# A change to a kernel

A Trainium2 kernel in raw Bass. Each change is traced through the code before it is run; then its result is given, and at the end why.

## The inputs

From the reference program:

~~~python
D_MODEL = 1024
BATCH = 1
SEQ = 512
DEPTH = 1
CTX_LEN = 256
GRID_W = 64
N_MOD = 6
ADA_SCALE = 0.5
LN_EPS = 1e-5
DN_ALPHA = (2 * DEPTH) ** 0.25
DN_BETA = (8 * DEPTH) ** -0.25
SSD_HEADS = 8
SSD_HEAD_DIM = 64
SSD_INNER = SSD_HEADS * SSD_HEAD_DIM
SSD_GROUPS = 2
SSD_STATE = 128
SSD_CONV = 3
SSD_CHUNK = 128
SSD_XBC = SSD_INNER + 2 * SSD_GROUPS * SSD_STATE
RWKV_HEADS = 4
RWKV_HEAD_DIM = 64
RWKV_WIDTH = RWKV_HEADS * RWKV_HEAD_DIM
RWKV_DECAY_LORA = 64
RWKV_ICLR_LORA = 64
RWKV_GATE_LORA = 128
RWKV_COLS = 3 * RWKV_WIDTH + 2 * RWKV_DECAY_LORA + 2 * RWKV_ICLR_LORA + RWKV_GATE_LORA
RWKV_LNX_EPS = 64e-5
GLA_HEADS = 4
GLA_KEY_DIM = 32
GLA_VAL_DIM = 64
GLA_K_WIDTH = GLA_HEADS * GLA_KEY_DIM
GLA_V_WIDTH = GLA_HEADS * GLA_VAL_DIM
GLA_GATE_LORA = 16
GLA_GATE_NORMALIZER = 16.0
GLA_CHUNK = 16
MIX_WIDTH = SSD_INNER + RWKV_WIDTH + GLA_V_WIDTH
N_EXPERTS = 64
TOP_K = 8
N_GROUPS = 8
TOPK_GROUPS = 4
EXPERT_DIM = 256
SHARED_DIM = 256
ROUTED_SCALE = 2.5
def setup_inputs(seed=0):
    out = dict(first_inputs(seed))
    for name, value in second_inputs(seed + 1).items():
        if name != "x":
            out[name + "_2"] = value
    return out
def setup_inputs(seed=0):
    import zlib
    import numpy as np
    out = dict(_drawn_inputs(seed))
    spreads = {}
    factors = {'ssd_conv_b': 3.512,
     'ssd_d': 3.195,
     'rwkv_w2': 3.695,
     'rwkv_a0': 6.4,
     'rwkv_kk': 2.67,
     'rwkv_lnx_w': 3.084,
     'rwkv_lnx_b': 4.662,
     'gla_norm_w': 2.88,
     'g_subln_2': 3.53,
     'g_ffn_2': 2.874,
     'g_final_2': 2.796}
    for name, (base, spread) in spreads.items():
        noise = np.random.default_rng([zlib.crc32(name.encode()), seed]).standard_normal(out[name].shape)
        drawn = base * np.exp(spread * noise) if base else spread * noise
        out[name] = jnp.asarray(drawn.astype(out[name].dtype))
    for name, factor in factors.items():
        out[name] = (out[name] * factor).astype(out[name].dtype)
    return out
~~~

## The kernel

This version passes the check below. Parts that the changes do not touch are left out, as marked.

~~~python
import numpy as np
import concourse.bass as bass
from concourse import mybir
from contextlib import ExitStack
F32 = mybir.dt.float32
I32 = mybir.dt.int32
ALU = mybir.AluOpType
ACT = mybir.ActivationFunctionType
AX = mybir.AxisListType
D = 1024
NIN = 3504
E05 = float(np.exp(-0.5))
ALPHA = float(2 ** 0.25)
def _const_mats():
    i = np.arange(128)
    s, t = i[:, None], i[None, :]
    m = {}
    for d in range(2):
        le = (s <= t) if d == 0 else (s >= t)
        lt = (s < t) if d == 0 else (s > t)
        gt = (s > t) if d == 0 else (s < t)
        b64 = s // 64 == t // 64
# ... lines 23 to 41 left out
    m["bd"] = s // 32 == np.arange(256)[None, :] // 64
    m["sw64"] = (s // 64 == t // 64) & ((s % 64 + 32) % 64 == t % 64)
    m["sw32"] = (s // 32 == t // 32) & ((s % 32 + 16) % 32 == t % 32)
    r0 = np.zeros((128, 128))
    r0[0] = 1
    m["row0"] = r0
    out, at, parts = {}, 0, []
# ... lines 49 to 54 left out
def _rope_tables():
    out = []
    for dim in (64, 32):
        half = dim // 2
        inv = 10000.0 ** (-np.arange(0, dim, 2, dtype=np.float32) / np.float32(dim))
        ang = np.arange(512, dtype=np.float32)[:, None] * inv.astype(np.float32)[None, :]
        c, s = np.cos(ang).T, np.sin(ang).T
        p = np.arange(128) % dim
        out.append(c[p % half])
        out.append(np.where((p < half)[:, None], -s[p % half], s[p % half]))
    return np.ascontiguousarray(np.stack(out, 1).astype(np.float32))
COLS = [("conv_w", 24), ("conv_b", 8), ("mu", 36), ("a0", 4), ("kk", 2), ("ka", 2), ("rk", 2),
        ("lnw", 2), ("lnb", 2), ("c", 8), ("cc", 8), ("g_mix", 16), ("g_ffn", 16), ("g_sub", 2),
        ("gla_w", 2), ("ssd_w", 4)]
ROWS = [("dtb", 16), ("alog", 16), ("ssd_d", 8), ("w0", 512), ("gb", 256), ("ln1w", 1024), ("ln1b", 1024),
        ("ln2w", 1024), ("ln2b", 1024), ("rb", 64), ("gfin", 1024), ("lam", 512)]
def _offsets(items):
    o, at = {}, 0
    for n, w in items:
        o[n] = (at, w)
        at += w
    return o, at
CO, CN = _offsets(COLS)
RO, RN = _offsets(ROWS)
class Queues:
    def __init__(self, nc, ctx):
        self.nc, self.ctx = nc, ctx
        self.q = {e: [] for e in ("pe", "act", "dve", "pool", "sp")}
        self.sem = {e: ctx.enter_context(nc.semaphore("s_" + e)) for e in ("pe", "act", "dve", "pool")}
        self.n = {e: 0 for e in self.sem}
        self.seen = {e: {} for e in self.q}
        self.dsem = [ctx.enter_context(nc.semaphore(f"s_dma{i}")) for i in range(48)]
        self.dn = [0] * 48
        self.dnext = 0
    def wait(self, e, *toks):
        for t in toks:
            if t is None:
                continue
            if isinstance(t, list):
                self.wait(e, *t)
                continue
            name, s, v = t
            if self.seen[e].get(name, 0) >= v:
                continue
            self.seen[e][name] = v
            self.q[e].append(lambda eng, s=s, v=v: eng.wait_ge(s, v))
    def op(self, e, fn, *toks, chain=None):
        self.wait(e, *toks)
        if (e != "pe" if chain is None else chain) and self.n[e]:
            self.wait(e, (e, self.sem[e], self.n[e]))
        self.n[e] += 1
        s = self.sem[e]
        self.q[e].append(lambda eng: fn(eng).then_inc(s, 1))
        return (e, s, self.n[e])
    def last(self, e):
        return (e, self.sem[e], self.n[e]) if self.n[e] else None
    def all(self):
        return [self.last(e) for e in self.sem]
    def dma(self, e, fn, *toks):
        i = self.dnext
        self.dnext = (i + 1) % 48
        s = self.dsem[i]
        if self.dn[i]:
            self.wait(e, (f"d{i}", s, self.dn[i]))
        self.wait(e, *toks)
        self.dn[i] += 16
        self.q[e].append(lambda eng: fn(eng).then_inc(s, 16))
        return (f"d{i}", s, self.dn[i])
    def barrier(self, engines=("pe", "act", "dve", "pool")):
        toks = self.all()
        for e in engines:
            self.wait(e, *toks)
    def emit(self):
        block = self.ctx.enter_context(self.nc.Block())
        for e, deco in (("sp", block.sync), ("act", block.scalar), ("dve", block.vector),
                        ("pool", block.gpsimd), ("pe", block.tensor)):
            lst = self.q[e]
            def body(eng, lst=lst):
                for f in lst:
                    f(eng)
            deco(body)
def run(*gens):
    gens = list(gens)
    while gens:
        for g in list(gens):
            try:
                next(g)
            except StopIteration:
                gens.remove(g)
class Ring:
    def __init__(self, K, buf, size):
        self.K, self.buf, self.size, self.pos, self.live = K, buf, size, 0, []
    def take(self, n):
        if self.pos + n > self.size:
            self.pos = 0
        a, b = self.pos, self.pos + n
        self.pos = b
        over = [x for x in self.live if x[0] < b and a < x[1]]
        self.live = [x for x in self.live if not (x[0] < b and a < x[1])]
        ent = [a, b, None]
        self.live.append(ent)
        for x in over:
            assert x[2] is not None, "ring slot still in use"
        return ent, self.buf[:, a:b], [x[2] for x in over]
    def load(self, srcs, n):
        ent, ap, over = self.take(n)
        toks = []
        for o, w, a, src in srcs:
            dst = ap[:, o:o + w]
            if a:
                dst = dst.rearrange("p (a b) -> p a b", a=a)
            toks.append(self.K.dma("sp", lambda e, dst=dst, src=src: e.dma_start(dst, src), over))
        return ent, ap, toks
def build(nc, A, out, DBG=None):
    ctx = ExitStack()
    with ctx:
        _program(nc, ctx, A, out, DBG)
def _program(nc, ctx, A, out, DBG):
    K = Queues(nc, ctx)
    op = K.op
    cmap, _ = _const_mats()
    def sb(name, shape, dt=F32, c=ctx):
        return c.enter_context(nc.sbuf_tensor(name, shape, dt))
    banks = [ctx.enter_context(nc.psum_tensor(f"ps{i}", [128, 512], F32)) for i in range(8)]
    free = [(b, None) for b in banks]
    def bank():
        b, tok = free.pop(0)
        K.wait("pe", tok)
        return b
    def give(b, *toks):
        free.append((b, list(toks)))
    def mm(o, l, r, *toks, start=True, stop=True, after=False):
        return op("pe", lambda e: e.matmul(o, l, r, start=start, stop=stop), *toks, chain=after)
    def tr(o, i, idn, *toks):
        return op("pe", lambda e: e.transpose(o, i, idn), *toks)
    def tt(o, a, b, alu, *toks, e="dve"):
        return op(e, lambda g: g.tensor_tensor(o, a, b, alu), *toks)
    def ts(o, a, s1, s2, o1, o2, *toks, e="dve"):
        if s2 is None:
            return op(e, lambda g: g.tensor_scalar(o, a, s1, None, o1), *toks)
        return op(e, lambda g: g.tensor_scalar(o, a, s1, s2, o1, o2), *toks)
    def stt(o, a, s, b, o1, o2, *toks):
        return op("dve", lambda g: g.scalar_tensor_tensor(out=o, in0=a, scalar=s, in1=b, op0=o1, op1=o2), *toks)
    def act(o, i, f, *toks, bias=None, scale=1.0, accum=None):
        kw = {"scale": scale}
        if bias is not None:
            kw["bias"] = bias
        if accum is not None:
            kw["accum_out"] = accum
        return op("act", lambda g: g.activation(o, i, f, **kw), *toks)
    def copy(o, i, *toks, e="dve"):
        if e == "act":
            return act(o, i, ACT.Copy, *toks)
        return op(e, lambda g: g.tensor_copy(o, i), *toks)
    def memset(o, v, *toks, e="pool"):
        return op(e, lambda g: g.memset(o, v), *toks)
    def recip(o, i, *toks):
        return op("dve", lambda g: g.reciprocal(o, i), *toks)
    def max8(o, i, *toks):
        return op("dve", lambda g: g.max(o, i), *toks)
    def strike(o, m, i, *toks):
        return op("dve", lambda g: g.match_replace(out=o, in_to_replace=m, in_values=i, imm_value=-3e38), *toks)
    def red(o, i, alu, *toks):
        return op("dve", lambda g: g.tensor_reduce(o, i, AX.X, alu), *toks)
    def dump(name, ap, *toks):
        if DBG is None or name not in DBG:
            return
        K.wait("sp", K.all())
        t = K.dma("sp", lambda e: e.dma_start(DBG[name], ap))
        for e in ("pe", "act", "dve", "pool"):
            K.wait(e, t)
    def bc(ap, n):
        return ap.unsqueeze(2).to_broadcast([ap.shape[0], ap.shape[1], n])
    def bcm(ap, n):
        return ap.unsqueeze(1).to_broadcast([ap.shape[0], n, ap.shape[1]])
    csb = sb("csb", [128, A["cst"].shape[1]])
    col = sb("col", [128, CN])
    xt = sb("xt", [128, 4, D])
    RS = 12288
    ringbuf = sb("ring", [128, RS])
    ring = Ring(K, ringbuf, RS)
# ... lines 236 to 238 left out
    def C(name):
        a, w = cmap[name]
        return csb[:, a:a + w]
    def cc(name, j=0, n=1):
        a = CO[name][0] + j
        return col[:, a:a + n]
    ident = C("ident")
    def rowload(dst, name, *toks, e="sp", j=0, n=None):
        a, w = RO[name]
        n = n or w
        src = A["rows"][:, a + j:a + j + n].partition_broadcast(128) if False else A["rows"][0:1, a + j:a + j + n].to_broadcast([128, n])
        return K.dma(e, lambda g: g.dma_start(dst, src), *toks)
    for e in ("pe", "dve", "act", "pool"):
        K.wait(e, t_cst, t_col)
    eps5 = sb("eps5", [128, 4])
    t_eps = memset(eps5[:, 0:1], 1e-5)
    memset(eps5[:, 1:2], 64e-5)
    memset(eps5[:, 2:3], 1e-6)
    t_eps = memset(eps5[:, 3:4], 1.0)
    K.wait("act", t_eps)
    EPS5, EPS64, EPS6, ONE = (eps5[:, j:j + 1] for j in range(4))
    stt6 = sb("stt6", [128, 2, 6])
    mv = sb("mv", [128, 2])
    rstd = sb("rstd", [128, 2])
    def ln_stats(src, *toks):
        for j in range(2):
            op("dve", lambda g, j=j: g.bn_stats(stt6[:, j, :], src[:, j * 512:(j + 1) * 512]), *toks)
        t = op("dve", lambda g: g.bn_aggr(mv[:, :], stt6[:, :, :]))
        t = act(rstd[:, 1:2], mv[:, 1:2], ACT.Sqrt, t, bias=EPS5)
        return recip(rstd[:, 0:1], rstd[:, 1:2], t)
    uT = sb("uT", [128, 8, 768])
    ym = uT[:, :, :].rearrange("p k t -> p (k t)")[:, 0:4096].rearrange("p (k t) -> p k t", k=8)
    modc = sb("modc", [128, 4, 8, 2])
    scv = sb("scv", [128, 8, 2])
    sig = sb("sigc", [128, 16])
    act(sig[:, 0:16], cc("c", 0, 16), ACT.Sigmoid)
    t = tt(sig[:, 0:16], sig[:, 0:16], cc("c", 0, 16), ALU.mult, K.last("act"))
    t_sc = copy(scv[:, :, :], sig[:, 0:16].rearrange("p (b k) -> p k b", b=2))
    def ada(sec, mrow, brow, g12=None):
        tb = K.dma("sp", lambda e: e.dma_start(brow[0:1, :], A["ada_b"][0:1, sec * D:(sec + 1) * D]), K.last("pe"))
        for h in range(2):
            w = sec * D + h * 512
            ent, wap, tk = ring.load([(0, 4096, 8, A["ada_w"][:, w:w + 512].rearrange("(k p) n -> p k n", p=128))], 4096)
            wv = wap.rearrange("p (k n) -> p k n", k=8)
            b = bank()
            mm(b[0:2, :], C("ones")[0:1, 0:2], brow[0:1, h * 512:(h + 1) * 512], tb, tk, t_sc, start=True, stop=False)
            for k in range(8):
                t = mm(b[0:2, :], scv[:, k, :], wv[:, k, :], start=False, stop=(k == 7))
            ent[2] = t
            t = act(mrow[0:2, h * 512:(h + 1) * 512], b[0:2, :], ACT.Copy, t, K.last("pe"))
            give(b, t)
            yield
        slot = {0: 0, 1: 1, 3: 2, 4: 3}.get(sec)
        if slot is not None:
            b = bank()
            for k in range(8):
                t = tr(b[:, 2 * k:2 * k + 2], mrow[0:2, k * 128:(k + 1) * 128], ident[0:2, 0:2], t)
            yield
            t = ts(modc[:, slot, :, :].rearrange("p k b -> p (k b)"), b[:, 0:16], 1.0 if slot in (1, 3) else 0.0, None, ALU.add, None, t)
            give(b, t)
        else:
            for h in range(2):
                b = bank()
                t = mm(b[:, :], C("row0")[0:2, :], mrow[0:2, h * 512:(h + 1) * 512], t)
                t2 = act(g12[:, 0 if sec == 2 else 1, h * 512:(h + 1) * 512], b[:, :], ACT.Copy, t)
                give(b, t2)
        yield
    with ExitStack() as s0:
# ... lines 307 to 324 left out
    xn = sb("xn", [128, 2, D], c=uctx)
    t_ctx = K.dma("sp", lambda e: e.dma_start(ctxt[:, :, :], A["ctx"].rearrange("(b p) d -> p b d", p=128)), K.all())
    t_mod = K.last("dve")
    xnt = [None, None]
    for b6 in range(6):
        src = ctxt[:, b6, :] if b6 < 2 else xt[:, b6 - 2, :]
        ln_stats(src, t_x, t_ctx)
        ts(xn[:, b6 % 2, :], src, mv[:, 0:1], rstd[:, 0:1], ALU.subtract, ALU.mult, xnt[b6 % 2])
        tn = K.last("dve")
        s = 1 if b6 < 2 else 0
        for hf in range(2):
# ... lines 336 to 354 left out
    def wload(c0, n):
        ent, wap, tk = ring.load([(0, 8 * n, 8, A["w_in"][:, c0:c0 + n].rearrange("(k p) n -> p k n", p=128))], 8 * n)
        return ent, wap.rearrange("p (k n) -> p k n", k=8), tk
    def proj_tok(wv, lo, n, b6, tk):
        b = bank()
        for k in range(8):
            t = mm(b[:, 0:n], uT[:, k, b6 * 128:(b6 + 1) * 128], wv[:, k, lo:lo + n], t_u, tk, start=(k == 0), stop=(k == 7))
        return b, t
    def proj_ch(wv, lo, n, tk, ctxtoo=True):
        b = bank()
        for k in range(8):
            t = mm(b[0:n, :], wv[:, k, lo:lo + n], uT[:, k, 256:768], t_u, tk, start=(k == 0), stop=(k == 7))
        b2 = None
        if ctxtoo:
            b2 = bank()
            for k in range(8):
                t = mm(b2[0:n, 0:256], wv[:, k, lo:lo + n], uT[:, k, 0:256], start=(k == 0), stop=(k == 7))
        return b, b2, t
    ent, wv, tk = wload(1536, 16)
# ... lines 374 to 377 left out
    ent[2] = K.last("pe")
# ... lines 379 to 381 left out
    act(sp1, sp1, ACT.Exp, scale=-1.0)
    t = act(sp1, sp1, ACT.Ln, bias=ONE)
    t_dt = stt(dtf, dtf, 0.0, sp1, ALU.max, ALU.add, t)
    ent, wv, tk = wload(0, 512)
# ... lines 386 to 389 left out
    ent[2] = K.last("pe")
    ent, wv, tk = wload(3248, 256)
# ... lines 392 to 395 left out
    ent[2] = K.last("pe")
    ent, wv, tk = wload(2832, 384)
# ... lines 398 to 401 left out
    b, b2, t = proj_ch(wv, 0, 128, tk)
    t1 = copy(gkT[:, 256:768], b[:, :], t, e="act")
    t2 = copy(gkT[:, 0:256], b2[:, 0:256], t, e="act")
    give(b, t1)
    give(b2, t2)
    ent[2] = K.last("pe")
    ent, wv, tk = wload(2704, 128)
    b, _, t = proj_ch(wv, 0, 128, tk, False)
    t1 = act(gqT[:, :], b[:, :], ACT.Copy, t, scale=32 ** -0.5)
    give(b, t1)
    ent[2] = t
    ent, wv, tk = wload(3216, 32)
    b, b2, t = proj_ch(wv, 0, 32, tk)
    t1 = copy(gdT[:, 256:768], b[0:32, :], t, e="act")
    t2 = copy(gdT[:, 0:256], b2[0:32, 0:256], t, e="act")
    give(b, t1)
    give(b2, t2)
    ent[2] = t
# ... lines 420 to 428 left out
        ent, wv, tk = wload(c0, w)
# ... lines 430 to 461 left out
        ent[2] = K.last("pe")
# ... lines 463 to 467 left out
    FW = [0, 1, 2, 3, 4, 5]
    BW = [1, 0, 5, 4, 3, 2]
    ORD = (FW, BW)
# ... lines 471 to 476 left out
    big, scr, over = ring.take(8704)
# ... lines 478 to 502 left out
        t1 = act(xst[:, u, :], b[:, :], ACT.Copy, t, K.last("dve"))
# ... lines 504 to 507 left out
        t2 = act(btk[:, u, :], b[:, 0:256], ACT.Copy, t)
# ... lines 509 to 572 left out
    seen = set()
# ... lines 574 to 604 left out
    big, scr, over = ring.take(8704)
# ... lines 606 to 618 left out
    t1 = K.dma("sp", lambda e: e.dma_start(gux[:, :], A["gux"]), K.all())
    t2 = K.dma("sp", lambda e: e.dma_start(gbr[:, :], A["rows"][0:1, RO["gb"][0]:RO["gb"][0] + 256]), K.all())
# ... lines 621 to 631 left out
    act(gf, gf, ACT.Exp, scale=-1.0)
# ... lines 633 to 635 left out
    def gla_unit(d, b6, first, s_in):
# ... lines 637 to 643 left out
        t3 = ts(cq[:, :], b[:, 0:128], 640.0, -640.0, ALU.min, ALU.max, t, K.last("act"))
        pe0 = K.last("pe")
        t2 = act(eq[:, 3, :], b[:, 384:512], ACT.Exp, t, pe0, K.last("dve"), scale=1.0 / 16)
# ... lines 647 to 657 left out
        S = Sg[:, d, :, :]
# ... lines 659 to 701 left out
    seen = set()
# ... lines 703 to 753 left out
        for lo, n_ in ((0, 512), (512, 256)):
# ... lines 755 to 761 left out
        for lo, n_ in ((0, 512), (512, 256)):
# ... lines 763 to 780 left out
    big, scr, over = ring.take(8192)
# ... lines 782 to 785 left out
    OPC = scr[:, 4096:5120].rearrange("p (a q t) -> p a q t", a=4, q=2)
    OPT = scr[:, 5120:6144].rearrange("p (a c) -> p a c", a=4)
    BV = sb("BV", [128, 256], c=s4)
    U0 = sb("U0", [128, 256], c=s4)
    TK = sb("TK", [128, 2, 128], c=s4)
    SA = sb("SA", [128, 256], c=s4)
    Hr = sb("Hr", [128, 2, 2, 64], c=s4)
    memset(Hr[:, :, :, :], 0.0, e="dve")
    def v4(x):
        return x.rearrange("p (h t) -> p h t", h=4)
    def hp(h):
        return slice(64 * (h % 2), 64 * (h % 2) + 64), h // 2
    def rw_unit(d, b6, first):
# ... lines 799 to 832 left out
        t_t = t
        def prod(i, j, msk, dst):
            b = bank()
            for h in (0, 2, 1, 3):
                ps_, q = hp(h)
                t = mm(b[:, h * 128:(h + 1) * 128], OPC[ps_, i, q, :], OPC[ps_, j, q, :], t_c, after=h == 1)
            t = tt(dst[:, :, :], v4(b[:, :]), bcm(C(msk), 4), ALU.mult, t)
            give(b, t)
            return t
# ... lines 842 to 915 left out
    seen = set()
# ... lines 917 to 925 left out
    t5 = tmp[:, 0:512]
    t6 = tmp2[:, 0:512]
    X = slice(256, 768)
# ... lines 929 to 956 left out
    K.barrier()
    s3.close()
    m1.close()
    g12 = sb("g12", [128, 2, D])
    with ExitStack() as s0:
        mrow = sb("mrow2", [2, D], c=s0)
        brow = sb("brow2", [1, D], c=s0)
        for s in (2, 3, 4, 5):
            run(ada(s, mrow, brow, g12))
        K.barrier()
    m2 = ExitStack()
    hT = sb("hT", [128, 8, 512], c=m2)
    fac = sb("fac", [128, 4, D], c=m2)
    wtok = sb("wtok", [128, 4, 64], c=m2)
    m3 = ExitStack()
    lnr = sb("lnr", [128, 4, D], c=m3)
    xn = sb("xn2", [128, 2, D], c=m3)
    rwt = sb("rwt", [128, 8, 64], c=m3)
    rb = sb("rb", [128, 64], c=m3)
    sel = sb("sel", [128, 64], c=m3)
    sco = sb("sco", [128, 64], c=m3)
    m8 = sb("m8", [128, 8, 8], c=m3)
    gs = sb("gs", [128, 32], c=m3)
    K.wait("sp", K.all())
    tl = [rowload(lnr[:, 0, :], "ln1w"), rowload(lnr[:, 1, :], "ln1b"),
          K.dma("sp", lambda e: e.dma_start(rwt[:, :, :], A["router_w"].rearrange("(k p) n -> p k n", p=128))),
          rowload(rb[:, :], "rb")]
    def out_proj(W, i, src, dst_fn):
        pass
    ents = []
    for hf in range(2):
        ent, wap, tk = ring.load([(0, 4096, 8, A["w_out"][:, hf * 512:(hf + 1) * 512].rearrange("(k p) n -> p k n", p=128))], 4096)
        wv = wap.rearrange("p (k n) -> p k n", k=8)
# ... lines 990 to 998 left out
        ent[2] = K.last("pe")
    def layer_norm(x, w, bb, *toks):
        ln_stats(x, *toks)
        ts(x, x, mv[:, 0:1], rstd[:, 0:1], ALU.subtract, ALU.mult)
        tt(x, x, w, ALU.mult, *toks)
        return tt(x, x, bb, ALU.add)
    xnt = [None, None]
    for i in range(4):
        layer_norm(xt[:, i, :], lnr[:, 0, :], lnr[:, 1, :], *tl)
        ln_stats(xt[:, i, :])
        tn = ts(xn[:, i % 2, :], xt[:, i, :], mv[:, 0:1], rstd[:, 0:1], ALU.subtract, ALU.mult, xnt[i % 2])
        for hf in range(2):
            b = bank()
            for k in range(4):
                t = tr(b[:, k * 128:(k + 1) * 128], xn[:, i % 2, (hf * 4 + k) * 128:(hf * 4 + k + 1) * 128], ident, tn)
            xnt[i % 2] = t
            for k in range(4):
                kk = hf * 4 + k
                t2 = act(hT[:, kk, i * 128:(i + 1) * 128], b[:, k * 128:(k + 1) * 128], ACT.Identity, t,
                         bias=modc[:, 2, kk, 0:1], scale=modc[:, 3, kk, 0:1])
            give(b, t2)
    t_h = K.last("act")
    dump("x1", xt[:, :, :])
    dump("hT", hT[:, :, :])
    for i in range(4):
# ... lines 1024 to 1037 left out
        tt(s3_, s3_, bc(gs[:, 24:32], 8), ALU.add)
        max8(gs[:, 8:16], sel[:, :])
        strike(sel[:, :], gs[:, 8:16], sel[:, :])
        ts(sel[:, :], sel[:, :], -2e38, None, ALU.is_lt, None)
        tt(sel[:, :], sel[:, :], sco[:, :], ALU.mult)
        red(gs[:, 0:1], sel[:, :], ALU.add)
        recip(gs[:, 1:2], gs[:, 0:1])
        ts(wtok[:, i, :], sel[:, :], gs[:, 1:2], 2.5, ALU.mult, ALU.mult)
    dump("wtok", wtok[:, :, :])
    K.barrier()
    m3.close()
    m4 = ExitStack()
    hid = sb("hid", [128, 2, 2, 512], c=m4)
    gsl = sb("gsl", [128, 2, 512], c=m4)
    hrel = [None, None]
    gi = 0
    for e in range(65):
        src = A["ew"][e] if e < 64 else A["sw"]
        ent, wap, tk = ring.load([(0, 6144, 0, src)], 6144)
        w1 = wap[:, 0:2048].rearrange("p (k n) -> p k n", k=8)
        w3 = wap[:, 2048:4096].rearrange("p (k n) -> p k n", k=8)
        w2 = wap[:, 4096:6144].rearrange("p (k n) -> p k n", k=2)
        H = hid[:, e % 2, :, :]
        for f in range(2):
            b = bank()
            for k in range(8):
                t = mm(b[:, :], w1[:, k, f * 128:(f + 1) * 128], hT[:, k, :], tk, t_h, start=(k == 0), stop=(k == 7))
            b2 = bank()
            for k in range(8):
                t2 = mm(b2[:, :], w3[:, k, f * 128:(f + 1) * 128], hT[:, k, :], start=(k == 0), stop=(k == 7))
            g = gsl[:, gi % 2, :]
            t = act(g, b[:, :], ACT.Silu, t, hrel[gi % 2])
            give(b, t)
            t = tt(H[:, f, :], g, b2[:, :], ALU.mult, t, t2)
            hrel[gi % 2] = t
            give(b2, t)
            gi += 1
        t_h2 = t
        for i in range(4):
            for n_ in range(2):
                b = bank()
                for f in range(2):
                    t = mm(b[:, :], H[:, f, i * 128:(i + 1) * 128], w2[:, f, n_ * 512:(n_ + 1) * 512], t_h2, start=(f == 0), stop=(f == 1))
                o = fac[:, i, n_ * 512:(n_ + 1) * 512]
                if e == 0:
                    t = ts(o, b[:, :], wtok[:, i, 0:1], None, ALU.mult, None, t)
                elif e < 64:
                    t = stt(o, b[:, :], wtok[:, i, e:e + 1], o, ALU.mult, ALU.add, t)
                else:
                    t = tt(o, b[:, :], o, ALU.add, t)
                give(b, t)
        ent[2] = K.last("pe")
    dump("fac", fac[:, :, :])
    K.barrier()
    m4.close()
# ... lines 1093 to 1102 left out
    m2.close()
    m6 = ExitStack()
    hT = sb("hT2", [128, 8, 512], c=m6)
    xn = sb("xn3", [128, D], c=m6)
    rope = sb("rope", [128, 4, 512], c=m6)
    t_rope = K.dma("sp", lambda e: e.dma_start(rope[:, :, :], A["rope"]), K.all())
    lamr = sb("lamr", [128, 512], c=m6)
    lms = sb("lms", [128, 8], c=m6)
# ... lines 1111 to 1122 left out
        tt(lms[:, 6 + l:7 + l], lms[:, 5:6], lms[:, 4:5], ALU.subtract, K.last("act"))
        ts(lms[:, 6 + l:7 + l], lms[:, 6 + l:7 + l], -li, None, ALU.add, None)
    def rms_rows(x, *toks):
        act(xn[:, :], x, ACT.Square, K.last("dve"), K.last("pe"), *toks, accum=mv[:, 0:1])
        act(rstd[:, 1:2], mv[:, 0:1], ACT.Sqrt, bias=EPS6, scale=1.0 / D)
        return recip(rstd[:, 0:1], rstd[:, 1:2], K.last("act"))
    def rms_T(gname, l):
        for i in range(4):
            rms_rows(xt[:, i, :])
            tn = ts(xn[:, :], xt[:, i, :], rstd[:, 0:1], None, ALU.mult, None, K.last("pe"))
            for hf in range(2):
                b = bank()
                for k in range(4):
                    t = tr(b[:, k * 128:(k + 1) * 128], xn[:, (hf * 4 + k) * 128:(hf * 4 + k + 1) * 128], ident, tn)
                for k in range(4):
                    kk = hf * 4 + k
                    t2 = act(hT[:, kk, i * 128:(i + 1) * 128], b[:, k * 128:(k + 1) * 128], ACT.Copy, t,
                             scale=cc(gname, l * 8 + kk))
                give(b, t2)
        return K.last("act")
    for l in range(2):
        t_h = rms_T("g_mix", l)
# ... lines 1145 to 1151 left out
        W2 = A["w_in_2"][l]
        def wl2(c0, n_):
            ent, wap, tk = ring.load([(0, 8 * n_, 8, W2[:, c0:c0 + n_].rearrange("(k p) n -> p k n", p=128))], 8 * n_)
            return ent, wap.rearrange("p (k n) -> p k n", k=8), tk
        rr = [None, None]
        n_ = 0
# ... lines 1158 to 1187 left out
        ent, wv, tk = wl2(3456, 8)
# ... lines 1189 to 1194 left out
        ent[2] = K.last("pe")
# ... lines 1196 to 1198 left out
        big, scr, over = ring.take(2048)
        for e in ("dve", "act", "pool"):
            K.wait(e, over)
        P = scr[:, 0:1024].rearrange("p (a b) -> p a b", a=2)
        PT = scr[:, 1024:2048].rearrange("p (a b c) -> p a b c", a=2, b=4)
        m8b = sb(f"m8b{l}", [128, 8], c=at)
        st = sb(f"st{l}", [128, 16], c=at)
        K.barrier()
        pn = 0
        def softmax(b, ns, bias, slot, k, *toks):
            p_ = P[:, slot, 0:ns]
            t = stt(p_, b[:, 0:ns], 0.125, bias, ALU.mult, ALU.add, *toks)
            give(b, t)
            red(st[:, k:k + 1], p_, ALU.max)
            t = ts(st[:, k:k + 1], st[:, k:k + 1], -1.0, None, ALU.mult, None)
            t = act(p_, p_, ACT.Exp, t, bias=st[:, k:k + 1], accum=st[:, k + 1:k + 2])
            return recip(st[:, k + 2:k + 3], st[:, k + 1:k + 2], t)
        for i in range(4):
            qs = slice(i * 128, (i + 1) * 128)
            ns = 128 * (i + 1)
            S_, W_, B_ = sc[:, 0:ns], wk[:, 0:ns], bi[:, 0:ns]
# ... lines 1220 to 1296 left out
        for hf in range(2):
# ... lines 1298 to 1313 left out
        gsl = sb(f"gsl{l}", [128, 2, 512], c=ff)
        t_h = rms_T("g_ffn", l)
# ... lines 1316 to 1336 left out
        for hf in range(2):
# ... lines 1338 to 1356 left out
    for i in range(4):
        rms_rows(xt[:, i, :])
        t = stt(xt[:, i, :], xt[:, i, :], rstd[:, 0:1], gfr, ALU.mult, ALU.mult, t_gf)
        t_o = K.dma("sp", lambda e, i=i: e.dma_start(od[:, i, :], xt[:, i, :]), t)
        K.wait("sp", t_o)
    for i in range(48):
        if K.dn[i]:
            K.wait("sp", (f"d{i}", K.dsem[i], K.dn[i]))
    m6.close()
    K.emit()
def _layout(I):
    a = {k: np.asarray(v) for k, v in I.items()}
    def colp(v):
        return v.reshape(-1, 128).T
# ... lines 1371 to 1383 left out
    def bdiag(x, n):
        k, m = x.shape[1:]
        o = np.zeros((n, 2 * m), x.dtype)
        for i in range(2):
            o[i * k:(i + 1) * k, i * m:(i + 1) * m] = x[i]
        return o
    def expert(w1, w3, w2):
        n = w1.shape[0]
        f = lambda w, k: w.reshape(n, k, 128, -1).transpose(0, 2, 1, 3).reshape(n, 128, -1)
        return np.concatenate([f(w1, 8), f(w3, 8), f(w2, 2)], 2)
    W = a["w_in_2"]
    ik = W[:, :, 1792:1824]
    w_in_2 = np.concatenate([W[:, :, 0:1024], W[:, :, 1832:2856], W[:, :, 1536:1792], ik, ik, ik, ik,
# ... lines 1397 to 1409 left out
def _declare(nc, arrays):
    return {k: nc.dram_tensor("in_" + k, v.shape, mybir.dt.from_np(v.dtype), kind="ExternalInput").ap()
            for k, v in arrays.items()}
def kernel(**inputs):
    import concourse.bacc as _bacc
    from concourse.bass_utils import run_bass_kernel_spmd as _run
    nc = _bacc.Bacc("TRN2", target_bir_lowering=False, num_devices=1)
    arrays = _layout(inputs)
    A = _declare(nc, arrays)
    out = nc.dram_tensor("out", (512, 1024), F32, kind="ExternalOutput").ap()
    build(nc, A, out)
    r = _run(nc, [{"in_" + k: v for k, v in arrays.items()}], core_ids=[0])
    return r.results[0]["out"].reshape(1, 512, 1024)
~~~

## The check

Each version is built for the chip and then run in the instruction-level simulator with its race detector on. The run must end, and the outputs must be finite and agree with the reference within bounds. A version can fail by a data race, a semaphore race, a deadlock, NaN or inf, wrong values, a read of memory that it has not written, or a refusal by the build. The simulator fills memory that was never written with NaN and refuses most reads of bytes that still belong to an earlier tile.

## Change 1, to the kernel above

~~~diff
--- before.py
+++ after.py
@@ -42,6 +42,11 @@
     m["bd"] = s // 32 == np.arange(256)[None, :] // 64
     m["sw64"] = (s // 64 == t // 64) & ((s % 64 + 32) % 64 == t % 64)
     m["sw32"] = (s // 32 == t // 32) & ((s % 32 + 16) % 32 == t % 32)
+    m["iota"] = t + 0 * s
+    m["one8"] = np.ones((128, 64))
+    ii = np.arange(128)[:, None]
+    m["ii"] = ii
+    m["tri64"] = (s < t)[:, 0:64]
     r0 = np.zeros((128, 128))
     r0[0] = 1
     m["row0"] = r0
@@ -86,6 +91,7 @@
         self.dsem = [ctx.enter_context(nc.semaphore(f"s_dma{i}")) for i in range(48)]
         self.dn = [0] * 48
         self.dnext = 0
+        self.parts, self.tag = {}, ""
     def wait(self, e, *toks):
         for t in toks:
             if t is None:
@@ -101,29 +107,50 @@
     def op(self, e, fn, *toks, chain=None):
         self.wait(e, *toks)
         if (e != "pe" if chain is None else chain) and self.n[e]:
-            self.wait(e, (e, self.sem[e], self.n[e]))
+            self.wait(e, (self.tag + e, self.sem[e], self.n[e]))
         self.n[e] += 1
         s = self.sem[e]
         self.q[e].append(lambda eng: fn(eng).then_inc(s, 1))
-        return (e, s, self.n[e])
+        return (self.tag + e, s, self.n[e])
     def last(self, e):
-        return (e, self.sem[e], self.n[e]) if self.n[e] else None
+        return (self.tag + e, self.sem[e], self.n[e]) if self.n[e] else None
     def all(self):
         return [self.last(e) for e in self.sem]
     def dma(self, e, fn, *toks):
         i = self.dnext
-        self.dnext = (i + 1) % 48
+        self.dnext = (i + 1) % len(self.dsem)
         s = self.dsem[i]
         if self.dn[i]:
-            self.wait(e, (f"d{i}", s, self.dn[i]))
+            self.wait(e, (f"{self.tag}d{i}", s, self.dn[i]))
         self.wait(e, *toks)
         self.dn[i] += 16
         self.q[e].append(lambda eng: fn(eng).then_inc(s, 16))
-        return (f"d{i}", s, self.dn[i])
+        return (f"{self.tag}d{i}", s, self.dn[i])
     def barrier(self, engines=("pe", "act", "dve", "pool")):
         toks = self.all()
         for e in engines:
             self.wait(e, *toks)
+    def part(self, name):
+        self.saved = (self.q, self.sem, self.n, self.seen, self.dsem, self.dn, self.dnext)
+        new = lambda n: self.ctx.enter_context(self.nc.semaphore(n))
+        if name not in self.parts:
+            self.parts[name] = ({e: new(f"{name}_{e}") for e in self.sem}, {e: 0 for e in self.sem},
+                                [new(f"{name}_d{i}") for i in range(8)], [0] * 8)
+        self.sem, self.n, self.dsem, self.dn = self.parts[name]
+        self.tag = name
+        self.q = {e: [] for e in self.q}
+        self.seen = {e: {} for e in self.q}
+        self.dnext = 0
+    def part_end(self, guard):
+        sub = self.q
+        self.q, self.sem, self.n, self.seen, self.dsem, self.dn, self.dnext = self.saved
+        self.tag = ""
+        for e in self.q:
+            def body(eng, e=e):
+                with guard(e, eng):
+                    for f in sub[e]:
+                        f(eng)
+            self.q[e].append(body)
     def emit(self):
         block = self.ctx.enter_context(self.nc.Block())
         for e, deco in (("sp", block.sync), ("act", block.scalar), ("dve", block.vector),
@@ -268,7 +295,7 @@
         return recip(rstd[:, 0:1], rstd[:, 1:2], t)
     uT = sb("uT", [128, 8, 768])
     ym = uT[:, :, :].rearrange("p k t -> p (k t)")[:, 0:4096].rearrange("p (k t) -> p k t", k=8)
-    modc = sb("modc", [128, 4, 8, 2])
+    modc = sb("modc", [128, 2, 8, 2])
     scv = sb("scv", [128, 8, 2])
     sig = sb("sigc", [128, 16])
     act(sig[:, 0:16], cc("c", 0, 16), ACT.Sigmoid)
@@ -288,7 +315,7 @@
             t = act(mrow[0:2, h * 512:(h + 1) * 512], b[0:2, :], ACT.Copy, t, K.last("pe"))
             give(b, t)
             yield
-        slot = {0: 0, 1: 1, 3: 2, 4: 3}.get(sec)
+        slot = {0: 0, 1: 1}.get(sec)
         if slot is not None:
             b = bank()
             for k in range(8):
@@ -300,7 +327,8 @@
             for h in range(2):
                 b = bank()
                 t = mm(b[:, :], C("row0")[0:2, :], mrow[0:2, h * 512:(h + 1) * 512], t)
-                t2 = act(g12[:, 0 if sec == 2 else 1, h * 512:(h + 1) * 512], b[:, :], ACT.Copy, t)
+                t2 = act(g12[:, {2: 0, 5: 1, 3: 2, 4: 3}[sec], h * 512:(h + 1) * 512], b[:, :], ACT.Identity, t,
+                         bias=1.0 if sec == 4 else 0.0)
                 give(b, t2)
         yield
     with ExitStack() as s0:
@@ -957,7 +985,7 @@
     K.barrier()
     s3.close()
     m1.close()
-    g12 = sb("g12", [128, 2, D])
+    g12 = sb("g12", [128, 4, D])
     with ExitStack() as s0:
         mrow = sb("mrow2", [2, D], c=s0)
         brow = sb("brow2", [1, D], c=s0)
@@ -965,7 +993,14 @@
             run(ada(s, mrow, brow, g12))
         K.barrier()
     m2 = ExitStack()
+    hD = nc.dram_tensor("h_rows", (512, D), F32, kind="Internal").ap()
+    yD = nc.dram_tensor("y_rows", (4096, D), F32, kind="Internal").ap()
+    t_hds = []
     hT = sb("hT", [128, 8, 512], c=m2)
+    w8 = sb("w8", [128, 4, 8], c=m2)
+    msk = sb("msk", [128, 4, 64], c=m2)
+    idx = sb("idx", [128, 96, 2], I32, c=m2)
+    ovi = sb("ovi", [1, 33], I32, c=m2)
     fac = sb("fac", [128, 4, D], c=m2)
     wtok = sb("wtok", [128, 4, 64], c=m2)
     m3 = ExitStack()
@@ -1006,16 +1041,17 @@
     for i in range(4):
         layer_norm(xt[:, i, :], lnr[:, 0, :], lnr[:, 1, :], *tl)
         ln_stats(xt[:, i, :])
-        tn = ts(xn[:, i % 2, :], xt[:, i, :], mv[:, 0:1], rstd[:, 0:1], ALU.subtract, ALU.mult, xnt[i % 2])
+        ts(xn[:, i % 2, :], xt[:, i, :], mv[:, 0:1], rstd[:, 0:1], ALU.subtract, ALU.mult, xnt[i % 2])
+        tt(xn[:, i % 2, :], xn[:, i % 2, :], g12[:, 3, :], ALU.mult)
+        tn = tt(xn[:, i % 2, :], xn[:, i % 2, :], g12[:, 2, :], ALU.add)
+        t_hd = K.dma("sp", lambda e, i=i, xn=xn: e.dma_start(hD[i * 128:(i + 1) * 128, :], xn[:, i % 2, :]), tn)
+        t_hds.append(t_hd)
         for hf in range(2):
             b = bank()
             for k in range(4):
                 t = tr(b[:, k * 128:(k + 1) * 128], xn[:, i % 2, (hf * 4 + k) * 128:(hf * 4 + k + 1) * 128], ident, tn)
-            xnt[i % 2] = t
-            for k in range(4):
-                kk = hf * 4 + k
-                t2 = act(hT[:, kk, i * 128:(i + 1) * 128], b[:, k * 128:(k + 1) * 128], ACT.Identity, t,
-                         bias=modc[:, 2, kk, 0:1], scale=modc[:, 3, kk, 0:1])
+            xnt[i % 2] = [t, t_hd]
+            t2 = act(hT[:, hf * 4:hf * 4 + 4, i * 128:(i + 1) * 128], v4(b[:, :]), ACT.Copy, t)
             give(b, t2)
     t_h = K.last("act")
     dump("x1", xt[:, :, :])
@@ -1038,55 +1074,260 @@
         tt(s3_, s3_, bc(gs[:, 24:32], 8), ALU.add)
         max8(gs[:, 8:16], sel[:, :])
         strike(sel[:, :], gs[:, 8:16], sel[:, :])
-        ts(sel[:, :], sel[:, :], -2e38, None, ALU.is_lt, None)
-        tt(sel[:, :], sel[:, :], sco[:, :], ALU.mult)
+        ts(msk[:, i, :], sel[:, :], -2e38, None, ALU.is_lt, None)
+        tt(sel[:, :], msk[:, i, :], sco[:, :], ALU.mult)
         red(gs[:, 0:1], sel[:, :], ALU.add)
         recip(gs[:, 1:2], gs[:, 0:1])
         ts(wtok[:, i, :], sel[:, :], gs[:, 1:2], 2.5, ALU.mult, ALU.mult)
     dump("wtok", wtok[:, :, :])
     K.barrier()
     m3.close()
+    BIG = 1048576.0
     m4 = ExitStack()
-    hid = sb("hid", [128, 2, 2, 512], c=m4)
+    BF = mybir.dt.bfloat16
+    rk = sb("rk", [128, 4, 96], c=m4)
+    jr = sb("jr", [128, 4, 64], c=m4)
+    val = sb("val", [128, 4, 96, 4], BF, c=m4)
+    eT = sb("eT", [64, 2, 512], c=m4)
+    ot = sb("ot", [64, 3, 32], c=m4)
+    nb = sb("nb", [64, 8], c=m4)
+    Pm = sb("Pm", [128, 3, 4, 128], BF, c=m4)
+    ixf = sb("ixf", [128, 96, 2], c=m4)
+    j8 = sb("j8", [128, 8, 64], c=m4)
+    iota = C("iota")
+    b = bank()
+    for i in range(4):
+        for i2 in range(i):
+            mm(b[:, 64 * i:64 * i + 64], C("ones"), msk[:, i2, :], K.last("dve"), start=(i2 == 0), stop=False)
+        t = mm(b[:, 64 * i:64 * i + 64], C("g128_1"), msk[:, i, :], K.last("dve"), start=(i == 0), stop=True)
+    mf = msk[:, :, :]
+    ts(rk[:, :, 0:64], mf, -BIG, BIG, ALU.mult, ALU.add)
+    t = tt(rk[:, :, 0:64], rk[:, :, 0:64], b[:, 0:256].rearrange("p (i e) -> p i e", i=4), ALU.add, t)
+    give(b, t)
+    for i in range(4):
+        op("dve", lambda g, i=i: g.tensor_tensor_scan(jr[:, i, :], C("one8"), msk[:, i, :], 0.0, ALU.mult, ALU.add))
+    tt(jr[:, :, :], jr[:, :, :], mf, ALU.subtract)
+    for i in range(4):
+        tt(j8[:, :, :], bcm(jr[:, i, :], 8), bc(iota[:, 0:8], 64), ALU.is_equal)
+        tt(j8[:, :, :], j8[:, :, :], bcm(wtok[:, i, :], 8), ALU.mult)
+        red(w8[:, i, :], j8[:, :, :], ALU.add)
+    b = bank()
+    for i in range(4):
+        t = mm(b[0:64, 0:1], msk[:, i, :], C("ones")[:, 0:1], start=(i == 0), stop=(i == 3))
+    ts(nb[:, 0:1], b[0:64, 0:1], 128.5, None, ALU.is_gt, None, t)
+    ts(nb[:, 1:2], b[0:64, 0:1], 256.5, None, ALU.is_gt, None)
+    t = ts(nb[:, 2:3], b[0:64, 0:1], 384.5, None, ALU.is_gt, None)
+    give(b, t)
+    tt(nb[:, 3:4], nb[:, 0:1], nb[:, 1:2], ALU.add)
+    t = tt(nb[:, 3:4], nb[:, 3:4], nb[:, 2:3], ALU.add)
+    b = bank()
+    t = mm(b[0:64, 0:1], C("tri64")[0:64, :], nb[:, 3:4], t)
+    t = copy(nb[:, 4:5], b[0:64, 0:1], t)
+    give(b, t)
+    tt(nb[:, 5:6], nb[:, 4:5], nb[:, 3:4], ALU.add)
+    O = ot[:, 0, :]
+    i32_ = iota[0:64, 0:32]
+    ts(O, i32_, nb[:, 4:5], None, ALU.is_ge, None)
+    ts(ot[:, 1, :], i32_, nb[:, 5:6], None, ALU.is_lt, None)
+    tt(O, O, ot[:, 1, :], ALU.mult)
+    ts(ot[:, 1, :], i32_, nb[:, 4:5], 1.0, ALU.subtract, ALU.add)
+    stt(ot[:, 1, :], ot[:, 1, :], -128.0, O, ALU.mult, ALU.mult)
+    t_O = K.last("dve")
+    b = bank()
+    mm(b[0:1, 0:32], C("ii")[0:64, :], O, t_O)
+    t = mm(b[0:1, 32:33], nb[:, 3:4], C("ones")[0:64, 0:1])
+    t_ov = copy(ovi[0:1, :], b[0:1, 0:33], t)
+    give(b, t_ov)
+    for q, src in enumerate((rk[:, :, 0:64], jr[:, :, :])):
+        b = bank()
+        for i in range(4):
+            t = tr(b[0:64, i * 128:(i + 1) * 128], src[:, i, :], ident, t_O)
+        t = copy(eT[:, q, :], b[0:64, :], t, e="act")
+        give(b, t)
+    b = bank()
+    for i in range(4):
+        mm(b[:, 32 * i:32 * i + 32], eT[:, 0, i * 128:(i + 1) * 128], O, t, start=True, stop=False)
+        t1 = mm(b[:, 32 * i:32 * i + 32], C("ones")[0:64, :], ot[:, 1, :], start=False, stop=True)
+    for i in range(4):
+        t2 = mm(b[:, 128 + 32 * i:160 + 32 * i], eT[:, 1, i * 128:(i + 1) * 128], O)
+    copy(rk[:, :, 64:96], b[:, 0:128].rearrange("p (i e) -> p i e", i=4), t2)
+    copy(val[:, :, 64:96, 2], b[:, 128:256].rearrange("p (i e) -> p i e", i=4))
+    copy(val[:, :, 0:64, 2], jr[:, :, :])
+    t = K.last("dve")
+    give(b, t)
+    memset(val[:, :, :, 3], 1.0, e="dve")
+    for i in range(4):
+        memset(val[:, i, :, 0], float(i), e="dve")
+        ts(val[:, i, :, 1], iota[:, 0:96], 0.0, C("ii"), ALU.mult, ALU.add)
+    t_val = K.last("dve")
+    bi_ = bank()
+    pmr = [None] * 3
+    pmt = [None] * 96
+    for n_ in range(96):
+        t = tt(Pm[:, n_ % 3, :, :], bcm(iota, 4), bc(rk[:, :, n_], 128), ALU.is_equal, pmr[n_ % 3])
+        for i in range(4):
+            t = mm(bi_[:, 4 * n_:4 * n_ + 4], Pm[:, n_ % 3, i, :], val[:, i, n_, :], t, t_val, start=(i == 0), stop=(i == 3))
+        pmr[n_ % 3] = t
+    R4 = bi_[:, 0:384].rearrange("p (b c) -> p b c", c=4)
+    off = sb("off", [128, 96], c=m4)
+    cvi = sb("cvi", [128, 96, 4], c=m4)
+    t = copy(cvi[:, :, :], R4, t)
+    give(bi_, t)
+    ts(off[:, :], cvi[:, :, 3], -BIG, BIG, ALU.mult, ALU.add)
+    stt(ixf[:, :, 0], cvi[:, :, 0], 128.0, cvi[:, :, 1], ALU.mult, ALU.add)
+    stt(ixf[:, :, 1], ixf[:, :, 0], 8.0, cvi[:, :, 2], ALU.mult, ALU.add)
+    tt(ixf[:, :, :], ixf[:, :, :], bc(off[:, :], 2), ALU.add)
+    t_ix = copy(idx[:, :, :], ixf[:, :, :])
+    dump("idx", ixf[:, :, :])
+    K.barrier()
+    m4.close()
+    m4 = ExitStack()
+    hid = sb("hid", [128, 2, 512], c=m4)
     gsl = sb("gsl", [128, 2, 512], c=m4)
-    hrel = [None, None]
-    gi = 0
-    for e in range(65):
-        src = A["ew"][e] if e < 64 else A["sw"]
-        ent, wap, tk = ring.load([(0, 6144, 0, src)], 6144)
-        w1 = wap[:, 0:2048].rearrange("p (k n) -> p k n", k=8)
-        w3 = wap[:, 2048:4096].rearrange("p (k n) -> p k n", k=8)
-        w2 = wap[:, 4096:6144].rearrange("p (k n) -> p k n", k=2)
-        H = hid[:, e % 2, :, :]
-        for f in range(2):
-            b = bank()
-            for k in range(8):
-                t = mm(b[:, :], w1[:, k, f * 128:(f + 1) * 128], hT[:, k, :], tk, t_h, start=(k == 0), stop=(k == 7))
-            b2 = bank()
-            for k in range(8):
-                t2 = mm(b2[:, :], w3[:, k, f * 128:(f + 1) * 128], hT[:, k, :], start=(k == 0), stop=(k == 7))
-            g = gsl[:, gi % 2, :]
-            t = act(g, b[:, :], ACT.Silu, t, hrel[gi % 2])
+    hg = sb("hg", [128, 3, D], c=m4)
+    hgT = sb("hgT", [128, 2, 8, 128], c=m4)
+    hd2 = sb("hd2", [128, 2, 256], c=m4)
+    hdT = sb("hdT", [128, 2, 2, 128], c=m4)
+    sl = sb("sl", [128, 2, 256], c=m4)
+    yb = sb("yb", [128, 3, D], c=m4)
+    t_hg = memset(hg[:, :, :], 0.0)
+    K.wait("pool", t_hds, t_ix, t_hg)
+    def block(n_, load_w, st):
+        g3, g2 = n_ % 3, n_ % 2
+        t_g = K.dma("pool", lambda e: e.indirect_dma_start(
+            out=hg[:, g3, :], out_offset=None, in_=hD, in_offset=bass.IndirectOffsetOnAxis(ap=idx[:, n_, 0:1], axis=0),
+            bounds_check=511, oob_is_err=False), st["hg"][g3])
+        yield
+        for q in range(2):
+            b = bank()
+            for k in range(4):
+                t = tr(b[:, k * 128:(k + 1) * 128], hg[:, g3, (q * 4 + k) * 128:(q * 4 + k + 1) * 128], ident, t_g, t_hg)
+            t2 = copy(hgT[:, g2, 4 * q:4 * q + 4, :], v4(b[:, :]), t, st["hgT"][g2], e="act" if q else "dve")
+            if q == 0:
+                ta = t2
+            give(b, t2)
+        st["hg"][g3] = t
+        yield
+        e1, wa, tk1 = load_w(0, 4096)
+        wv = wa.rearrange("p (k n) -> p k n", k=8)
+        b = bank()
+        for k in range(8):
+            t = mm(b[:, :], hgT[:, g2, k, :], wv[:, k, :], ta, t2, tk1, start=(k == 0), stop=(k == 7))
+        e1[2] = t
+        st["hgT"][g2] = t
+        t3 = act(sl[:, g2, :], b[:, 0:256], ACT.Silu, t, st["sl"][g2])
+        t4 = tt(hd2[:, g2, :], sl[:, g2, :], b[:, 256:512], ALU.mult, t3, st["hd2"][g2])
+        st["sl"][g2] = t4
+        give(b, t4)
+        yield
+        b = bank()
+        for q in range(2):
+            t = tr(b[:, q * 128:(q + 1) * 128], hd2[:, g2, q * 128:(q + 1) * 128], ident, t4)
+        st["hd2"][g2] = t
+        t = act(hdT[:, g2, :, :], b[:, 0:256].rearrange("p (q s) -> p q s", q=2), ACT.Copy, t, st["hdT"][g2])
+        give(b, t)
+        yield
+        e2, wb, tk2 = load_w(4096, 2048)
+        w2 = wb.rearrange("p (k n) -> p k n", k=2)
+        te = []
+        for q in range(2):
+            b = bank()
+            for k in range(2):
+                t5 = mm(b[:, :], hdT[:, g2, k, :], w2[:, k, q * 512:(q + 1) * 512], t, tk2, start=(k == 0), stop=(k == 1))
+            t6 = copy(yb[:, g3, q * 512:(q + 1) * 512], b[:, :], t5, st["yb"][g3], e="act" if q else "dve")
+            te.append(t6)
+            give(b, t6)
+        e2[2] = t5
+        st["hdT"][g2] = t5
+        t_s = K.dma("pool", lambda e: e.indirect_dma_start(
+            out=yD, out_offset=bass.IndirectOffsetOnAxis(ap=idx[:, n_, 1:2], axis=0), in_=yb[:, g3, :], in_offset=None,
+            bounds_check=4095, oob_is_err=False), *te)
+        st["yb"][g3] = t_s
+        st["all"].append(t_s)
+        yield
+    def fresh():
+        return {"hg": [None] * 3, "hgT": [None] * 2, "sl": [None] * 2, "hd2": [None] * 2, "hdT": [None] * 2,
+                "yb": [None] * 3, "all": []}
+    def static_w(e):
+        return lambda lo, n: ring.load([(0, n, 0, A["ew"][e][:, lo:lo + n])], n)
+    st = fresh()
+    live = []
+    for n_ in range(64 + 4):
+        for g in list(live):
+            if next(g, None) is None and g.gi_frame is None:
+                live.remove(g)
+        if n_ < 64:
+            g = block(n_, static_w(n_), st)
+            next(g)
+            live.append(g)
+    for g in live:
+        for _ in g:
+            pass
+    ent, wap, tk = ring.load([(0, 6144, 0, A["sw"])], 6144)
+    wv = wap[:, 0:4096].rearrange("p (k n) -> p k n", k=8)
+    w2 = wap[:, 4096:6144].rearrange("p (k n) -> p k n", k=2)
+    for f in range(2):
+        b = bank()
+        for k in range(8):
+            t = mm(b[:, :], wv[:, k, f * 128:(f + 1) * 128], hT[:, k, :], tk, t_h, start=(k == 0), stop=(k == 7))
+        b2 = bank()
+        for k in range(8):
+            t2 = mm(b2[:, :], wv[:, k, 256 + f * 128:384 + f * 128], hT[:, k, :], start=(k == 0), stop=(k == 7))
+        t = act(gsl[:, f, :], b[:, :], ACT.Silu, t)
+        give(b, t)
+        t = tt(hid[:, f, :], gsl[:, f, :], b2[:, :], ALU.mult, t, t2)
+        give(b2, t)
+    t_h2 = t
+    for i in range(4):
+        for n_ in range(2):
+            b = bank()
+            for f in range(2):
+                t = mm(b[:, :], hid[:, f, i * 128:(i + 1) * 128], w2[:, f, n_ * 512:(n_ + 1) * 512], t_h2, start=(f == 0), stop=(f == 1))
+            t = copy(fac[:, i, n_ * 512:(n_ + 1) * 512], b[:, :], t, e="act")
             give(b, t)
-            t = tt(H[:, f, :], g, b2[:, :], ALU.mult, t, t2)
-            hrel[gi % 2] = t
-            give(b2, t)
-            gi += 1
-        t_h2 = t
-        for i in range(4):
-            for n_ in range(2):
-                b = bank()
-                for f in range(2):
-                    t = mm(b[:, :], H[:, f, i * 128:(i + 1) * 128], w2[:, f, n_ * 512:(n_ + 1) * 512], t_h2, start=(f == 0), stop=(f == 1))
-                o = fac[:, i, n_ * 512:(n_ + 1) * 512]
-                if e == 0:
-                    t = ts(o, b[:, :], wtok[:, i, 0:1], None, ALU.mult, None, t)
-                elif e < 64:
-                    t = stt(o, b[:, :], wtok[:, i, e:e + 1], o, ALU.mult, ALU.add, t)
-                else:
-                    t = tt(o, b[:, :], o, ALU.add, t)
-                give(b, t)
-        ent[2] = K.last("pe")
+    ent[2] = K.last("pe")
+    K.barrier(("pe", "act", "dve", "pool", "sp"))
+    for e in K.q:
+        K.wait(e, t_ov, st["all"])
+    nreg = {}
+    def load_n(e):
+        def f(eng):
+            nreg[e] = eng.alloc_register("over_" + e)
+            eng.reg_load(nreg[e], ovi[0:1, 32:33])
+        K.q[e].append(f)
+    for e in K.q:
+        load_n(e)
+    ent, scr, over = ring.take(6144)
+    K.wait("sp", over)
+    mfree = free[:]
+    for i in range(32):
+        K.part("ov")
+        free[:] = [(b, None) for b in banks]
+        def dyn_w(lo, n, i=i, scr=scr):
+            def f(eng):
+                v = eng.value_load(ovi[0:1, i:i + 1], min_val=0, max_val=63)
+                return eng.dma_start(scr[:, lo:lo + n], A["ew"][bass.ds(v, 1), :, lo:lo + n].rearrange("o p n -> p (o n)"))
+            return [0, 0, None], scr[:, lo:lo + n], [K.dma("sp", f)]
+        so = fresh()
+        for _ in block(64 + i, dyn_w, so):
+            pass
+        for e in K.q:
+            K.wait(e, K.all(), so["all"])
+        K.part_end(lambda e, eng, i=i: eng.If_cmp(nreg[e], i, "IS_GT"))
+    free[:] = mfree
+    ent[2] = K.all()
+    K.barrier()
+    m4.close()
+    m4 = ExitStack()
+    yr = sb("yr", [128, 2, 4, D], c=m4)
+    yv = yD.rearrange("(i p j) d -> i p j d", p=128, j=8)
+    yt = [None, None]
+    for i in range(4):
+        for q in range(2):
+            t = K.dma("sp", lambda e, i=i, q=q: e.dma_start(yr[:, q, :, :], yv[i, :, 4 * q:4 * q + 4, :]), yt[q])
+            for j in range(4):
+                t2 = stt(fac[:, i, :], yr[:, q, j, :], w8[:, i, 4 * q + j:4 * q + j + 1], fac[:, i, :], ALU.mult, ALU.add, t)
+            yt[q] = t2
     dump("fac", fac[:, :, :])
     K.barrier()
     m4.close()
@@ -1103,8 +1344,8 @@
     m2.close()
     m6 = ExitStack()
     hT = sb("hT2", [128, 8, 512], c=m6)
-    xn = sb("xn3", [128, D], c=m6)
-    rope = sb("rope", [128, 4, 512], c=m6)
+    xn = g12[:, 1, :]
+    rope = g12[:, 2:4, :].rearrange("p a (b n) -> p (a b) n", b=2)
     t_rope = K.dma("sp", lambda e: e.dma_start(rope[:, :, :], A["rope"]), K.all())
     lamr = sb("lamr", [128, 512], c=m6)
     lms = sb("lms", [128, 8], c=m6)
@@ -1123,13 +1364,13 @@
         tt(lms[:, 6 + l:7 + l], lms[:, 5:6], lms[:, 4:5], ALU.subtract, K.last("act"))
         ts(lms[:, 6 + l:7 + l], lms[:, 6 + l:7 + l], -li, None, ALU.add, None)
     def rms_rows(x, *toks):
-        act(xn[:, :], x, ACT.Square, K.last("dve"), K.last("pe"), *toks, accum=mv[:, 0:1])
+        act(xn, x, ACT.Square, K.last("dve"), K.last("pe"), *toks, accum=mv[:, 0:1])
         act(rstd[:, 1:2], mv[:, 0:1], ACT.Sqrt, bias=EPS6, scale=1.0 / D)
         return recip(rstd[:, 0:1], rstd[:, 1:2], K.last("act"))
     def rms_T(gname, l):
         for i in range(4):
             rms_rows(xt[:, i, :])
-            tn = ts(xn[:, :], xt[:, i, :], rstd[:, 0:1], None, ALU.mult, None, K.last("pe"))
+            tn = ts(xn, xt[:, i, :], rstd[:, 0:1], None, ALU.mult, None, K.last("pe"))
             for hf in range(2):
                 b = bank()
                 for k in range(4):
@@ -1390,7 +1631,8 @@
     def expert(w1, w3, w2):
         n = w1.shape[0]
         f = lambda w, k: w.reshape(n, k, 128, -1).transpose(0, 2, 1, 3).reshape(n, 128, -1)
-        return np.concatenate([f(w1, 8), f(w3, 8), f(w2, 2)], 2)
+        w13 = np.concatenate([w1.reshape(n, 8, 128, -1), w3.reshape(n, 8, 128, -1)], 3)
+        return np.concatenate([w13.transpose(0, 2, 1, 3).reshape(n, 128, -1), f(w2, 2)], 2)
     W = a["w_in_2"]
     ik = W[:, :, 1792:1824]
     w_in_2 = np.concatenate([W[:, :, 0:1024], W[:, :, 1832:2856], W[:, :, 1536:1792], ik, ik, ik, ik,
~~~

### Trace

1. Hunks in diff order.
- Constants: `iota`, `one8`, `ii`, `tri64` widen `csb`.
- `Queues`: tags, `part`, `part_end`, and 4+8 new semaphores named "ov".
- `modc` shrinks to 2 slots. `g12` grows to 4 rows. Sections 3 and 4 go to rows 2 and 3.
- New DRAM `hD` and `yD`. New `w8`, `msk`, `idx`, `ovi` in `m2`.
- Norm loop: modulation on DVE, a DMA of `xn` to `hD`, and a plain copy to `hT`.
- Router: keeps `msk`.
- First `m4`: ranks, slots and indices. Second `m4`: gather, expert, scatter, then 32 guarded overflow blocks. Third `m4`: combine from `yD`.
- Layer 2: `xn` and `rope` alias `g12`.
- `_layout`: w1 and w3 are interleaved per k.

2. Constants. `_const_mats` is partly left out, so the packing is unseen. `bd` is already 256 wide, so widths other than 128 exist. By the printed pattern `g128_1` would be s<t, an exclusive rank. Its line is left out and is not guessed at.

3. `part` and semaphore counts. All parts share "ov" counters, which grow as the program is built. Part i runs only if the register is greater than i. With total 3, parts 0, 1, 2 run and 3 to 31 are skipped, so no later running part expects increments from a skipped one. Tags keep `ovpool` apart from `pool`. The part's end line `K.wait(e, K.all(), so["all"])` covers every queue, `sp` included. No deadlock or semaphore race is seen.

4. `g12`. Row 3 gets scale + 1 and row 2 the shift. `K.barrier()` follows the `ada` calls, so the DVE reads are ordered. `bias=1.0` is an immediate; the Trainium skill allows immediates for scale and bias.

5. `hD` writes. At i=0 DVE writes `xn[:,0]`, and `t_hd` 0 reads it on DMA. At i=1 the same happens in slot 1. At i=2 DVE waits on `xnt[0] = [t, t_hd]`, so on DMA 0. At i=3 it waits on DMA 1. DMAs 2 and 3 are still reading `xn2` slots 0 and 1 when the loop ends. Who waits for them? None before `K.wait("pool", t_hds, t_ix, t_hg)`, much later.

6. Is there an earlier indirect order? After the loop come router ops and `K.barrier()`, whose tokens are `self.all()`: pe, act, dve, pool. DMA semaphores are not in it. `dump` returns at once with `DBG` None. The printed code issues no further DMA before the gather, so no reuse of a DMA semaphore orders these two. The printed lines of the router loop show no DMA wait. The DMA page of the Trainium skill states that the completion semaphore is the order an author has.

7. Does the freed space get rewritten? `m3` and the first `m4` start at the same base if allocation is a stack. `lnr` is 4·1024·4 = 16384 bytes. `xn2` slot 0 is 16384 to 20480, slot 1 is 20480 to 24576. First `m4`: rk 1536, jr 1024, val 3072, eT 4096, ot 384, nb 32, Pm 3072, ixf 768, j8 2048, sum 16032. `off` takes 16032 to 16416 and `cvi` 16416 to 17952. So `t = copy(cvi[:, :, :], R4, t)` on DVE writes bytes that DMA 2 reads. The wait on that copy is PE's token, which does not include DMA 2.

8. Second `m4`: hid 4096, gsl 4096, so `hg` is 8192 to 20480 and covers slot 0 wholly. `t_hg = memset(hg[:, :, :], 0.0)` runs on pool before the line `K.wait("pool", t_hds, ...)`. The wait comes one instruction late for the memset. This is a second unordered write against DMA 2. `hgT` at 20480 is written only after the gather, which follows that wait, so slot 1 is covered. In time DMA 2 would normally have landed long before; the order is nonetheless missing.

9. Rank arithmetic. An unselected entry holds 2^20 plus a count, exact in fp32. Groups in `b` run one after another, so a `start` clearing bits of finished columns does no harm. For overflow slot s, the rank becomes rank − 128(s − start + 1). Unused slots get rank 0 for all tokens and a nonsense index, but their blocks are skipped. bf16 holds 0..127, 0..8 and 1.0 exactly. `jr` is the inclusive scan less the mask, so the eight chosen experts get j = 0..7.

10. `Pm` with three slots: trip 0 writes slot 0, trip 3 waits on `pmr[0]`, trip 95 writes slot 2 after trip 92's matmuls. `bi_` holds 384 columns, within 512, and DVE reads it only after the last matmul.

11. Block pipeline. Each `ring.load` entry gets its token in the same generator step (`e1[2] = t`, `e2[2] = t5`), so the assertion holds. `hg` slots wait for the transposes, `yb` slots for the scatter, `hgT`, `hd2`, `sl` and `hdT` for their readers. Rows skipped by the bounds check keep zeros or older finite rows, so no NaN arises.

12. Overflow. `scr` is reloaded in part i+1 only after part i's closing waits. `ovi` is waited through `t_ov`. Each engine loads a register from SBUF; the Trainium skill does not say whether the builder accepts this form.

13. Combine. Every token has 8 chosen experts, so all 4096 rows of `yD` are written. SP's main wait covers `st["all"]`, and running parts cover their own scatters. `yr` slots wait through `yt[q]`. Scatters write different rows; a detector that treats an indirect write as the whole tensor could complain, which remains open.

14. Layer 2 aliases. The `rope` DMA waits on `K.all()`, and `xn` reuses row 1 after its DVE readers. The weight layout matches `wv` with w1 in columns 0 to 255 and w3 in 256 to 511.

15. Weighing. Values and bank use hold up. A defect in the printed order is the read of `xn2` slot 0 by the third `hD` DMA, first against DVE's late writes (`cvi`, then `off`), then against pool's memset of `hg`. It is missing on every schedule as an ordering, although the times are far apart. The forecast is a data race. The doubt is whether the detector goes by ordering or by actual overlap in time.

Verdict before the run: it fails with a data race (chance of passing: 35 in 100).

### Result

The version failed with a data race.

~~~text
RaceCondition: Single-core race (core 0)
WRITE(cvi) without proper synchronization with prior op READ(xn2) that updates s_dma2 to 32, but this WRITE only waited on s_dma2 >= 16. The prior op is SDMA packets on HWDGE queue of SP (qSPDynamicHW) engines 0,1,2,3,4,5,6,7,8,9,10,11,12,13,14,15 (#50 on engine 0).
Prior Instruction I-143 :  SP DMACopy wait:S[s_dve]>=1046 out=[dt.float32@h_rows_set+262144:[[1024, 128], [1, 1024]]] in=[dt.float32@xn2_set:[[2048, 128], [1, 1024]]] queue=qSPDynamicHW mode=Copy oob_is_err=True cce_op=AluOpType.bypass single_packet=False ant_dge_precooked=True  update:S[s_dma2]+=16
Current Instruction I-10156 : DVE TensorCopy wait:S[s_dve]>=1288 out=[dt.float32@cvi_set:[[384, 128], [1, 384]]] in=[dt.float32@ps5_set:[[512, 128], [1, 384]]]  update:S[s_dve]++1
~~~

## Why change 1 failed

Another version passed the same check. Against the failing version (the hunks that bear on the fault; 5 others are left out):

~~~diff
--- before.py
+++ after.py
@@ -1081,6 +1083,8 @@
         ts(wtok[:, i, :], sel[:, :], gs[:, 1:2], 2.5, ALU.mult, ALU.mult)
     dump("wtok", wtok[:, :, :])
     K.barrier()
+    for e in K.sem:
+        K.wait(e, t_hds)
     m3.close()
     BIG = 1048576.0
     m4 = ExitStack()
~~~

The rule comes from the message and from the DMA skill page: the full increment of a DMA's completion semaphore shows that it has finished with its bytes, and here DVE had not waited for it.

In the norm loop, `t_hd = K.dma("sp", ... hD[i * 128:(i + 1) * 128, :], xn[:, i % 2, :])` reads `xn2`. Offset 262144 = 2·128·1024 elements makes I-143 the trip i=2, which reads slot 0 and raises s_dma2 to 32. The slot's reuse guard covers trips 0 and 1 only. `K.barrier()` before `m3.close()` waits on `self.all()`, which holds the four engine semaphores and no DMA. The first `m4` then reuses the space. `t = copy(cvi[:, :, :], R4, t)`, I-10156, had seen only s_dma2 >= 16 on DVE.

In the kernel before the change no DMA read `xn2`. PE's transposes did, and the barrier covered them.

The repair's `for e in K.sem: K.wait(e, t_hds)` before `m3.close()` makes all four engines wait for those reads, which cures the fault.

The same order is missing on a chip. A late read would put `cvi` values into `h_rows`. Since s_dve goes from 1046 to 1288 between the two waits, the DMA has likely landed long before. Actual harm was not run.

The trace in hindsight. The forecast was right. Steps 5 to 7 decided it: trips 2 and 3 unguarded, a barrier without DMA tokens, and `cvi` at bytes 16416 to 17952 inside slot 0 at 16384 to 20480. The sums recount, and the message names exactly that pair.



Step 2 left `g128_1` unseen. Step 6 relied on partly omitted router lines, and the message bears it out.

Step 8's second fault, `memset(hg[:, :, :], 0.0)` ahead of Pool's wait, is real by the code. The passing version does not have it, since Pool is in `K.sem`.

The failing version reached the race detector, so the build had accepted step 12's register loads. The pass answers step 13's doubt about the scatters, for the simulator only, provided that the 5 hunks left out do not touch them. Step 15's doubt closes too: the checker objected on semaphore values waited for.

To carry over. When a change adds a DMA that reads a scoped buffer, check that every engine writing the reused space waits for the last DMA on each slot, and look whether the barrier at the scope's end includes DMA semaphores at all: where it does not, as here, those waits have to be added.
